# A change to a kernel

A Trainium2 kernel in Tile. Each change is traced through the code before it is run; then its result is given, and at the end why.

## The inputs

From the reference program:

~~~python
D_MODEL = 2048
BATCH = 1
SEQ = 256
DEPTH = 1
CONV_WIDTH = D_MODEL // 2
DW_CONV_SIZE = 31
SG_WIDTH = D_MODEL // 2
SG_CHUNK = 128
SG_GROUPS = 8
SG_GROUP_DIM = SG_WIDTH // SG_GROUPS
N_HEADS = D_MODEL // 128
N_KV_GROUPS = 4
HEADS_PER_GROUP = N_HEADS // N_KV_GROUPS
HEAD_DIM = D_MODEL // 32
CMP_BLOCK = 32
CMP_STRIDE = 16
CMP_HIDDEN = 4 * HEAD_DIM
SLC_BLOCK = 64
SLC_TOP_N = 16
WINDOW = 512
NSA_Q_BLOCK = 64
D_FF = 5632
FFN_CONV_SIZE = 3
A_IN = 2 * CONV_WIDTH
B_IN = 2 * SG_WIDTH
Q_IN = N_HEADS * HEAD_DIM
KV_IN = 6 * N_KV_GROUPS * HEAD_DIM
NSA_GATE_IN = 3 * N_HEADS
MERGE_IN = 3 * D_MODEL
N_IN = A_IN + B_IN + Q_IN + KV_IN + NSA_GATE_IN + MERGE_IN
EPS = 1e-6
NEG = -1e30
FORCE = 1e4
kernel_name = "hybrid_conformer_gmlp_nsa_block"
~~~

The reference program's inputs, by name, type and shape:

~~~text
x: float32 [1, 256, 2048]
norm_mix_pre: float32 [1, 2048]
norm_mix_post: float32 [1, 2048]
norm_ffn_pre: float32 [1, 2048]
norm_ffn_post: float32 [1, 2048]
w_in: float32 [1, 2048, 12848]
conv_a_w: float32 [1, 31, 1024]
conv_a_b: float32 [1, 1024]
ln_a_g: float32 [1, 1024]
ln_a_b: float32 [1, 1024]
w_a_out: float32 [1, 1024, 2048]
ln_b_g: float32 [1, 1024]
ln_b_b: float32 [1, 1024]
sg_w: float32 [1, 8, 128, 128]
sg_b: float32 [1, 8, 128]
w_b_out: float32 [1, 1024, 2048]
cmp_pe_k: float32 [1, 32, 64]
cmp_w1_k: float32 [1, 32, 64, 256]
cmp_w2_k: float32 [1, 256, 64]
cmp_pe_v: float32 [1, 32, 64]
cmp_w1_v: float32 [1, 32, 64, 256]
cmp_w2_v: float32 [1, 256, 64]
w_c_out: float32 [1, 1024, 2048]
w_o: float32 [1, 2048, 2048]
w_up: float32 [1, 2048, 11264]
ffn_conv_w: float32 [1, 3, 11264]
ffn_conv_b: float32 [1, 11264]
w_down: float32 [1, 5632, 2048]
~~~

## The kernel

This version passes the check below. Parts that the changes do not touch are left out, as marked.

~~~python
from collections import deque
from contextlib import ExitStack
import concourse.bass as bass
import concourse.tile as tile
from concourse import mybir
from concourse._compat import with_exitstack
F32 = mybir.dt.float32
R = mybir.dt.float32r
AF = mybir.ActivationFunctionType
ALU = mybir.AluOpType
AX = mybir.AxisListType
PSUM = bass.MemoryType.PSUM
D = 2048
T = 256
KT = 16
FF = 5632
NFT = FF // 128
EPS = 1e-6
EARLY = [(0, 1), (2, 3), (4, 5), (6, 7), (8, 9), (11, 12), (13, 14), (15, 16), (17, 18), (19, 20)]
LATE = []
PLAIN = [*range(22, 33), 10, 21, *range(33, NFT)]
PAIRS = EARLY + LATE
FIRST = "PPPYPPQPPYPPPQPPYPPQPPYPPQPPYPPQPP"
SECOND = "PPPRRRRWPYWPPQWPWPYGPPQPPYPPQKPYKPQKPYKBPQKK"
MADE = [(p, j) for p, steps in enumerate((FIRST, SECOND)) for j, c in enumerate(c for c in steps if c in "QY") if c == "Y"]
BA, BB, BC, BG = 2100, 2200, 2200, 2500
PR = 1000
WARM = [512] * 12 + [128] * 2
S1, S2, S3 = 6, 12, 14
TINY = 1e-30
NEG = -1e30
C_NMP, C_NFP, C_CW, C_CB, C_LG, C_LB, C_PK, C_PV, C_FW, C_FB = 0, 16, 32, 280, 288, 296, 304, 320, 336, 600
N_FP = 688
K_MK, K_CA, K_C1, K_BM, K_KM, K_RJ, K_ID, K_END = 0, 256, 288, 320, 448, 512, 516, 644
@with_exitstack
def block(ctx: ExitStack, tc: tile.TileContext, x, xf, fp, cst, rows, sgw, w1, w2, wf_a, wt_bv, wf_bu, wf_c,
          wt_vs, wf_q, wt_g, wt_p, wt_o, wf_up, wt_dn, wt_dq, out):
    nc = tc.nc
    V, S, PE, G = nc.vector, nc.scalar, nc.tensor, nc.gpsimd
    PZ = ctx.enter_context(tc.tile_pool(name="pz", bufs=1))
    P0 = ctx.enter_context(tc.tile_pool(name="p0", bufs=1))
    PH_ctx = ExitStack()
    PH = PH_ctx.enter_context(tc.tile_pool(name="ph", bufs=1, side="right"))
    PS = ctx.enter_context(tc.tile_pool(name="ps", bufs=4, space=PSUM))
    marks = set()
    PB = {}
    def banks(single, double):
        if PB:
            PB["ctx"].close()
        PB["ctx"] = ctx.enter_context(ExitStack())
        PB["pool"] = PB["ctx"].enter_context(tc.tile_pool(name=f"pb{single}{len(marks)}", bufs=single, space=PSUM))
        PB["double"] = double
    def bank(shape, name):
        return PB["pool"].tile(shape, F32, tag="bg", name=name)
    def two_banks(shape, name):
        return PB["pool"].tile(shape, F32, tag="bg2", bufs=PB["double"], name=name)
    def row(i0, n):
        return bass.AP(tensor=rows.tensor, offset=rows.offset + i0, ap=[[0, 128], [1, n]])
    bg = deque()
    debt = [0.0]
    def pump(ns):
        debt[0] = min(debt[0], 0.0) + ns if not bg else debt[0] + ns
        while bg and debt[0] > 0:
            try:
                debt[0] -= next(bg[0])
            except StopIteration:
                bg.popleft()
    uid = [0]
    behind = []
    def fetch(src, n):
        uid[0] += 1
        raw = P0.tile([128, 1024], F32, tag="wraw", bufs=5, name=f"wraw{uid[0]}")
        fetched[0] = nc.sync.dma_start(raw[:, :n], src).ins
        return raw
    fetched = [None]
    def rests(name):
        return P0.tile([128, 1152], R, tag="wlo", bufs=4, name=name)
    def spread(k):
        return k % 8 * 128 + (0, 16, 20)[(k > 0) + (k == KT - 1)]
    def split2(raw):
        hi = P0.tile([128, 1024], R, tag="whi", bufs=4, name="s" + raw.name)
        lo = rests("r" + raw.name)[:, 0:1024]
        for c in (slice(0, 512), slice(512, 1024)):
            with chained():
                a = S.activation(hi[:, c], raw[:, c], AF.Copy)
                v = V.tensor_sub(lo[:, c], raw[:, c], hi[:, c].bitcast(F32))
            chain[:] = [a.ins, v.ins]
        return hi, lo
    chain = []
    def chained():
        order = ExitStack()
        for ins in chain:
            order.enter_context(tc.issue_after(ins))
        return order
    def piece(src, n, into=None, first=None):
        raw = fetch(src, n)
        if into:
            hl = into.pop(0)
            hi, lo = hl[:, 0], hl[:, 1]
        else:
            hi = P0.tile([128, 1024], R, tag="whi", bufs=4, name=f"whi{uid[0]}")
            lo = rests(f"wlo{uid[0]}")
        with ExitStack() as order:
            if behind:
                for ins in behind.pop(0):
                    order.enter_context(tc.issue_after(ins))
            else:
                order.enter_context(tc.high_priority(offset=int(PR)))
            S.activation(hi[:, :n], raw[:, :n], AF.Copy)
            if first is None:
                V.tensor_sub(lo[:, :n], raw[:, :n], hi[:, :n].bitcast(F32))
            else:
                apart(lo, raw, hi, first)
        return hi, lo
    def apart(lo, raw, hi, first, do=None):
        for a, b, to in ((0, 128, 0), (128, 1024, 144)) if first else ((0, 896, 16), (896, 1024, 916)):
            x = (lo[:, to:to + b - a], raw[:, a:b], hi[:, a:b].bitcast(F32))
            if do:
                do(V, V.tensor_sub, *x)
            else:
                V.tensor_sub(*x)
    def granule(src, feat=False):
        return [piece(src[:, a:a + 1024], 1024, first=not a if feat else None) for a in (0, 1024)]
    def ftile(src, mov):
        hs = granule(src, True)
        ps = PS.tile([128, 2, T], F32, tag="acc", name=f"ps{uid[0]}")
        mm_f(ps, hs, mov)
        return ps
    def mm_f(ps, ws, mov):
        for run in lumps(ps, ws, mov):
            run()
    def lumps(ps, ws, mov, t=None):
        ts = slice(0, T) if t is None else slice(t * 128, t * 128 + 128)
        n = 8 * len(ws)
        m = 8 if n > 8 else 7
        def h(ks):
            for k in ks:
                c = (k % 8) * 128
                ins = PE.matmul(ps[:, :, ts], lhsT=ws[k // 8][0][:, c:c + 128], rhs=mov[:, k, :, ts],
                                start=(k == 0 and not t), stop=(k == n - 1), skip_group_check=t is not None).ins
            return ins
        def l(ks):
            for k in ks:
                c = spread(k)
                ins = PE.matmul(ps[:, 1, ts], lhsT=ws[k // 8][1][:, c:c + 128], rhs=mov[:, k, 0, ts], start=False,
                                stop=False, skip_group_check=True).ins
            return ins
        return [lambda: h(range(m)), lambda: l(range(n)), lambda: h(range(m, n))]
    pe_last = [None]
    def in_line(work, *args):
        with tc.issue_after(pe_last[0]):
            pe_last[0] = work(*args)
    def mm_t(ps, xh, xl, hi, lo, first, last):
        PE.matmul(ps, lhsT=xh, rhs=hi, start=first, stop=False)
        PE.matmul(ps, lhsT=xh, rhs=lo, start=False, stop=False)
        return PE.matmul(ps, lhsT=xl, rhs=hi, start=False, stop=last).ins
    def until(name):
        while name not in marks:
            try:
                debt[0] -= next(bg[0])
            except StopIteration:
                bg.popleft()
    def mark(name):
        marks.add(name)
        yield 0
    T1 = {}
    def fsum(ps, dst, scale=1.0, rb=None):
        t1 = T1["pool"].tile([128, T], F32, tag="q", bufs=T1["bufs"], name=f"t1_{uid[0]}")
        with tc.high_priority(offset=int(PR)):
            S.activation(t1, ps[:, 1], AF.Copy)
            V.tensor_add(t1 if rb is not None else dst, ps[:, 0], t1)
            if rb is not None:
                V.scalar_tensor_tensor(dst, t1, scale, rb, op0=ALU.mult, op1=ALU.mult)
    act_last = [None]
    def rsqrt(pool, var, n, nm):
        if n == T:
            y, t = q1("rsy" + nm), q1("rst" + nm)
        else:
            y = pool.tile([128, n], F32, tag=f"rs_y{n}", bufs=2, name="rsy" + nm)
            t = pool.tile([128, n], F32, tag=f"rs_t{n}", bufs=2, name="rst" + nm)
        act_last[0] = S.activation(y, var, AF.Sqrt).ins
        V.reciprocal(y, y)
        V.tensor_mul(t, y, y)
        V.scalar_tensor_tensor(t, t, -0.5, var, op0=ALU.mult, op1=ALU.mult)
        V.scalar_tensor_tensor(y, t, 1.5, y, op0=ALU.add, op1=ALU.mult)
        return y
    fps = PZ.tile([128, N_FP], F32, name="fps")
    idn = PH.tile([128, 128], F32, name="idn")
    P1c = ExitStack()
    P1 = P1c.enter_context(tc.tile_pool(name="p1", bufs=1))
    T1["pool"], T1["bufs"] = P1, 12
    def q1(name, shape=(128, T)):
        return P1.tile(list(shape), F32, tag="q", bufs=12, name=name)
    def s16(pool, shape, dt, name):
        return pool.tile(shape, dt, tag="s16", bufs=1 if pool is P0 else 3, name=name)
    def s8(shape, dt, name):
        return P1.tile(shape, dt, tag="s8", bufs=4, name=name)
    xt = s16(P1, [128, KT, T], F32, "xt")
    raws = []
    def xin(a, b, queue=nc.sync):
        with ExitStack() as after:
            if a >= 4:
                after.enter_context(tc.issue_after(fetched[0]))
            fetched[0] = queue.dma_start(xt[:, a:b], xf[:, a:b]).ins
    xin(0, 1, S)
    S.dma_start(fps[:, 0:C_CW], fp[:, 0:C_CW])
    xin(1, 2, S)
    raws.append(fetch(wt_bv[0, :, 0:512], 512))
    nc.sync.dma_start(raws[0][:, 512:], wt_bv[0, :, 512:])
    raws.append(fetch(wt_bv[1], 1024))
    for k in range(2, 5):
        if k % 2 == 0:
            xin(k, k + 2)
        raws.append(fetch(wt_bv[k], 1024))
    warm = PZ.tile([128, 1], F32, name="warm")
    G.memset(warm, 1.0)
# ... lines 217 to 219 left out
    wz = P1.tile([128, 512], mybir.dt.bfloat16, tag="q", bufs=12, name="wz")
    G.memset(wz, 1.0)
    wp0 = PS.tile([128, 512], F32, tag="acc", name="warm0")
    for n in WARM:
        PE.matmul(wp0[:, 0:n], lhsT=wz[:, 0:128], rhs=wz[:, 0:n], start=True, stop=True)
    cs = P1.tile([128, K_END - 128], F32, name="cs")
    ones = P1.tile([128, 128], F32, name="ones")
    G.memset(ones, 1.0 / 1024)
    def diag(r, nm):
        dg = q1(f"dg{nm}", (128, 128)) if nm[0] == "h" else small(f"dg{nm}", (128, 128))
        return dg, V.tensor_scalar(dg, ident, r, None, op0=ALU.mult).ins
    def norm1(parts, nm, n=1):
        v = PZ.tile([128, n], F32, tag=f"ssv{n}", bufs=4, name="ssv" + nm)
        V.reduce_sum(v, parts, axis=AX.X)
        variance[0] = V.tensor_scalar(v, v, 1.0 / D, EPS, op0=ALU.mult, op1=ALU.add).ins
        return rsqrt(PZ, v, n, nm)
    variance = [None]
    junk = P0.tile([128, 512], mybir.dt.bfloat16, name="junk")
    hT = PH.tile([128, KT, 2, T], R, tag="hT", name="hT")
    PH.tile([128, 120], F32, name="fill")
    def enter(k):
        w = fps[:, C_NMP + k:C_NMP + k + 1]
        with chained():
            a = S.activation(hT[:, k, 0], xt[:, k], AF.Copy, scale=w)
            v = V.scalar_tensor_tensor(hT[:, k, 1], xt[:, k], w, hT[:, k, 0].bitcast(F32), op0=ALU.mult,
                                       op1=ALU.subtract)
        chain[:] = [a.ins, v.ins]
    sq = s8([128, 4, T], F32, "sq")
    def square(k):
        i = k % 3 + 1 if k else 0
        with chained():
            a = S.activation(sq[:, i], xt[:, k], AF.Square)
            if k:
                v = V.tensor_add(sq[:, 0], sq[:, 0], sq[:, i])
                chain[:] = [a.ins, v.ins]
# ... lines 255 to 257 left out
    rh = P1.tile([128, 2], F32, name="rh")
# ... lines 259 to 263 left out
    def tables(i):
        if i == 0:
            nc.sync.dma_start(fps[:, C_CW:], fp[:, C_CW:])
            G.tensor_scalar(fps[:, C_CW:C_CB], fps[:, C_CW:C_CB], 0.5, None, op0=ALU.mult)
        elif i == 1:
            nc.sync.dma_start(cs, cst[:, 0:K_END - 128])
        elif i == 2:
            nc.sync.dma_start(rgb.rearrange("p a n -> p (a n)"), row(4096, 2048))
        elif i == 4:
            nc.sync.dma_start(rsg[:, 0], sgw)
            for g in range(8):
                G.affine_select(rsg[:, 0, g], rsg[:, 0, g], pattern=[[1, 128]], compare_op=ALU.is_ge, fill=0.0,
                                base=0, channel_multiplier=-1)
        elif i == 5:
            nc.sync.dma_start(rsg[:, 1].rearrange("p g t -> p (g t)"), row(6144, 1024))
    def rms_sum():
        ssp = bank([128, 2], "ssp")
        for t in range(2):
            in_line(lambda: PE.matmul(ssp[:, t:t + 1], lhsT=sq[:, 0, t * 128:t * 128 + 128], rhs=ones[:, 0:1],
                                      start=True, stop=True).ins)
        with tc.high_priority(offset=int(PR)):
            v = PZ.tile([128, 2], F32, tag="ssv2", bufs=4, name="ssvx")
            V.tensor_scalar(v, ssp, 1024.0 / D, EPS, op0=ALU.mult, op1=ALU.add)
            r0 = rsqrt(PZ, v, 2, "x")
            V.tensor_scalar(rh, r0, 0.5, None, op0=ALU.mult)
            return r0, [diag(r0[:, t:t + 1], f"h{t}")[0] for t in range(2)]
    def rms_all(dgs):
        rbp = bank([128, T], "rbp")
        for t in range(2):
            in_line(lambda: PE.matmul(rbp[:, t * 128:t * 128 + 128], lhsT=ones, rhs=dgs[t], start=True, stop=True).ins)
        with tc.high_priority(offset=int(PR)):
            S.activation(rb, rbp, AF.Copy, scale=1024.0)
    parts = []
    for k in range(2):
        enter(k)
        parts.append(split2(raws[k]))
    pv = {(cb, t): PS.tile([128, 512], F32, tag="acc", name=f"pv{cb}_{t}") for cb in range(2) for t in range(2)}
    tss = [slice(t * 128, t * 128 + 128) for t in range(2)]
    for k in range(KT):
        for j, cb in ((k, 0), (k, 1)) if k < 14 else ((14, 0), (15, 0)) if k == 15 else ():
            hi, lo = parts[j]
            c = slice(cb * 512, cb * 512 + 512)
            if k:
                for t in range(2):
                    ops = (pv[cb, t], hT[:, j, 0, tss[t]], hT[:, j, 1, tss[t]], hi[:, c], lo[:, c], False, j == KT - 1)
                    if k < 13:
                        mm_t(*ops)
                    elif (k, cb, t) == (13, 0, 0):
                        pe_last[0] = mm_t(*ops)
                    else:
# ... lines 314 to 322 left out
        if n < KT:
            if n >= 5:
                if n in (6, 8, 10):
                    xin(*{6: (6, 8), 8: (8, 12), 10: (12, 16)}[n])
                raws.append(fetch(wt_bv[n], 1024))
            enter(n)
            parts.append(split2(raws[n]))
            with tc.issue_after(fetched[0]):
                if n == 5:
                    nc.sync.dma_start(idn, cst[:, K_ID:K_ID + 128])
                elif n >= 9:
                    tables(n - 9)
        if k >= 4:
# ... lines 336 to 340 left out
    def gelus(cb):
        for t in range(2):
            with tc.high_priority(offset=int(PR)):
                S.activation(vb[:, t, cb * 512:cb * 512 + 512], pv[cb, t], AF.Gelu, scale=r0[:, t:t + 1])
# ... lines 345 to 352 left out
    def lnb_gen():
        mv = P1.tile([128, 2, 2], F32, name="mv")
        st = P1.tile([128, 2, 2, 6], F32, name="bst")
# ... lines 356 to 360 left out
        var = P1.tile([128, 2], F32, name="bvar")
# ... lines 362 to 364 left out
        for t in range(2):
            V.tensor_scalar(vb[:, t], vb[:, t], mv[:, t, 0:1], r[:, t:t + 1], op0=ALU.subtract, op1=ALU.mult)
            yield 600
            for c in range(2):
# ... lines 369 to 373 left out
                yield 600
    bg.append(lnb_gen())
    bg.append(mark("vb"))
    G.memset(hb[:, :, 0:30], 0.0)
    At = s16(P1, [128, 8, 2, T], R, "At")
    def conv_gen(i):
        js = (2 * i, 2 * i + 1)
        def w(j, k):
            return fps[:, C_CW + j * 31 + k:C_CW + j * 31 + k + 1]
        for j in js:
            S.activation(ca[:, j], hb[:, j, 30:286], AF.Identity, bias=fps[:, C_CB + j:C_CB + j + 1],
                         scale=w(j, 30))
        for k in range(30):
            for j in js:
                V.scalar_tensor_tensor(ca[:, j], hb[:, j, k:k + T], w(j, k), ca[:, j], op0=ALU.mult,
                                       op1=ALU.add)
                yield 400
    def lna_gen():
        def total(acc, nm):
            ps = bank([128, T], "lnp" + nm)
            PE.matmul(ps, lhsT=ones, rhs=acc, start=True, stop=True)
            return ps
# ... lines 396 to 431 left out
    BUDGET = BA
    for j in range(8):
# ... lines 434 to 442 left out
        if j % 2:
            bg.append(conv_gen(j // 2))
        pump(BUDGET)
    bg.append(lna_gen())
    bg.append(mark("A"))
    BUDGET = BB
    ub = s8([128, 8, T], F32, "ub")
    Bt_box = {}
    def sg_gen(gi):
        ps = bank([128, 2, 128], f"psg{gi}")
        for t in range(2):
            PE.matmul(ps[:, t], lhsT=vb[:, t, gi * 128:gi * 128 + 128], rhs=rsg[:, 0, gi], start=True, stop=True)
        f = q1(f"sgf{gi}", (128, 2, 128))
        V.tensor_add(f, ps, rsg[:, 1, gi][:, None, :].to_broadcast([128, 2, 128]))
        u = ub[:, gi]
        V.tensor_mul(u, u, f.rearrange("p a t -> p (a t)"))
        yield 740
        Bt = Bt_box["t"]
        S.activation(Bt[:, gi, 0], u, AF.Copy)
        V.tensor_sub(Bt[:, gi, 1], u, Bt[:, gi, 0].bitcast(F32))
        yield 350
    Bt_box["t"] = s16(P1, [128, 8, 2, T], R, "Bt")
# ... lines 465 to 475 left out
    BUDGET = BC
# ... lines 477 to 481 left out
    kcb = P1.tile([128, 2, 32], F32, name="kcb")
    vbd = P1.tile([128, 2, 4, 128], F32, name="vbd")
# ... lines 484 to 490 left out
    def cmp_prep(kv):
# ... lines 492 to 494 left out
        for c in range(4):
            tmp = q1(f"bt{kv}{c}", (128, 4, 4, 16))
            G.memset(tmp[:, :, :, 15], 0.0)
            for i in range(4):
                jj = 4 * c + i
                V.tensor_scalar(tmp[:, i, :, 0:15], kd_t[:, kv, :, 2 * jj:2 * jj + 225:16], pe[:, jj:jj + 1], None,
                                op0=ALU.add)
                yield 150
            tf = tmp.rearrange("p i g n -> p i (g n)")
            S.activation(bk[:, 4 * c:4 * c + 4, 0], tf, AF.Copy)
            V.tensor_sub(bk[:, 4 * c:4 * c + 4, 1], tf, bk[:, 4 * c:4 * c + 4, 0].bitcast(F32))
            yield 350
    def cmp_gen(kv):
# ... lines 508 to 528 left out
        hid = P1.tile([128, 2, 64], F32, tag="hid", bufs=2, name=f"hid{kv}")
        for h in range(2):
            th = P1.tile([128, 64], F32, tag="hth", bufs=2, name=f"hth{kv}{h}")
# ... lines 532 to 556 left out
    sel = P1.tile([128, 64], F32, name="sel")
    with tc.issue_after(fetched[0]):
        V.tensor_add(sel, idn[:, 0:64], idn[:, 64:128])
    for kv in range(2):
        bg.append(cmp_prep(kv))
        bg.append(cmp_gen(kv))
    kkv = s8([128, 2, 1024], F32, "kkv")
    kk = kkv[:, 0].rearrange("p (g b t) -> p g b t", g=2, b=2)
# ... lines 565 to 569 left out
    gsg = P1.tile([128, 2, 48], F32, name="gsg")
    pvs = [[PS.tile([128, 304 if b == 0 else 256], F32, tag="acc", name=f"pvs{t}{b}") for b in range(2)]
           for t in range(2)]
    for b, (w, each, a0) in enumerate(((304, 3, 0), (256, 4, KT * 304))):
        for k0 in range(0, KT, each):
            ks = range(k0, min(k0 + each, KT))
            hi, lo = piece(wt_vs[:, a0 + k0 * w:a0 + (ks[-1] + 1) * w], len(ks) * w)
            for i, k in enumerate(ks):
                c = slice(i * w, i * w + w)
                for t in range(2):
                    ts = slice(t * 128, t * 128 + 128)
                    mm_t(pvs[t][b], hT[:, k, 0, ts], hT[:, k, 1, ts], hi[:, c], lo[:, c], k == 0, k == KT - 1)
            pump(BUDGET * len(ks) * w / 2240)
        for t in range(2):
            with tc.high_priority(offset=int(PR)):
# ... lines 585 to 588 left out
    V.tensor_scalar(gsgf, gsgf, 1.0, 0.5, op0=ALU.add, op1=ALU.mult)
# ... lines 590 to 595 left out
    def cmp_attn(qt):
# ... lines 597 to 603 left out
        m = P1.tile([128, 16], F32, tag="cm", name=f"cm{qt}")
        def bc(a):
            return a[:, None, :].to_broadcast([128, 16, 16])
        def bi(a):
            return a[:, :, None].to_broadcast([128, 16, 16])
        V.tensor_add(e, psf, bc(cs[:, K_CA + qt * 16:K_CA + qt * 16 + 16]))
        V.reduce_max(m, e, axis=AX.X)
# ... lines 611 to 615 left out
        V.reduce_sum(m, e, axis=AX.X)
        V.tensor_scalar(m, m, TINY, None, op0=ALU.max)
# ... lines 618 to 629 left out
    def in_turns(work):
        last = None
        for out, lhsT, rhs, start, stop in work:
            with ExitStack() as order:
                if last is not None:
                    order.enter_context(tc.issue_after(last))
                last = PE.matmul(out, lhsT=lhsT, rhs=rhs, start=start, stop=stop, skip_group_check=True).ins
    half = [slice(0, 64), slice(64, 128)]
    class Unit:
        def __init__(self, qt, gg, br):
            self.at = qt, gg, br
            self.nm = f"{qt}{gg}{br}"
        def scores(self):
# ... lines 643 to 649 left out
            m = self.m = P1.tile([128, 2, 8], F32, tag="am", bufs=2, name="am" + self.nm)
# ... lines 651 to 707 left out
    def attn():
        units = [Unit(qt, gg, br) for qt in range(2) for gg in range(2) for br in range(2)]
        yield from units[0].scores()
        for n, u in enumerate(units):
            if n + 1 < len(units):
                yield from units[n + 1].scores()
            yield from u.weights()
            if u.at[2] == 0:
                O = bank([128, 4, 128], "O" + u.nm)
            yield from u.values(O)
    for qt in range(2):
        bg.append(cmp_attn(qt))
    def alloc_C():
        Ct_box["t"] = s16(P1, [128, 8, 2, T], R, "Ct")
        Ct_box["ep"] = s16(P1, [128, 2, 2, 4, T], F32, "ep")
        banks(2, 1)
        yield 0
    def single():
        banks(4, 0)
        yield 0
    bg.append(alloc_C())
    bg.append(attn())
    bg.append(single())
    bg.append(mark("C"))
    BUDGET = BG
    mac = s16(P0, [128, 2, D], F32, "mac")
    mix = {}
    made = tc.dram_tile([max(len(MADE), 1), 128, 2560], F32, name="made")
    def weight_sums(quads, room):
        for n in quads:
            p, j = MADE[n]
            y = room(n)
            L, U = slice(0, 512), slice(512, 1024)
# ... lines 741 to 759 left out
    MIXER = min(len(MADE), 8)
    making, now = weight_sums(range(MIXER), lambda n: P1.tile([128, 2560], F32, tag="wsum", name=f"wsum{n}")), [None]
    def branch(bi, act_of):
        for cb in range(4):
            pg = [PS.tile([128, 512], F32, tag="acc", name=f"pg{bi}{cb}{t}") for t in range(2)]
# ... lines 765 to 786 left out
            py = [PS.tile([128, 512], F32, tag="acc", name=f"py{bi}{cb}{t}") for t in range(2)]
# ... lines 788 to 816 left out
            if bi == 2:
                bg.append(mix_gen(cb))
            pump(BUDGET)
    def mix_gen(cb):
        for k in range(4 * cb, 4 * cb + 4):
            pt = bank([128, T], f"pm{k}")
            for t in range(2):
                PE.transpose(pt[:, t * 128:t * 128 + 128], mac[:, t, k * 128:k * 128 + 128], ident)
            S.activation(mix["h"][:, k], pt, AF.Copy, scale=0.5)
            V.scalar_tensor_tensor(mix["l"][:, k], pt, 0.5, mix["h"][:, k].bitcast(F32), op0=ALU.mult,
                                   op1=ALU.subtract)
            yield 500
    branch(0, lambda: Bt_box["t"])
    branch(1, lambda: At)
    until("A")
    branch(2, lambda: Ct_box["t"])
    for _ in making:
        pass
# ... lines 835 to 841 left out
    ss1 = [PZ.tile([128, 4], F32, tag="ss4", bufs=3, name=f"ss1{t}") for t in range(2)]
    ss2 = PZ.tile([128, 2, 8], F32, tag="ss8", name="ss2")[:, :, 0:4]
    po = {}
    def wo(cb, p):
        return wt_o[cb * 4 + p // 2][:, (p % 2) * 1024:(p % 2) * 1024 + 1024]
    def mm_o(cb, t, p, hl, halves=(0, 1)):
        if p == 0 and 0 in halves:
            po[cb, t] = PS.tile([128, 512], F32, tag="acc", name=f"po{cb}_{t}")
        ts = slice(t * 128, t * 128 + 128)
        for i in halves:
            k = 2 * p + i
            last = mm_t(po[cb, t], mh[:, k, ts], ml[:, k, ts], hl[0][:, i * 512:i * 512 + 512],
                        hl[1][:, i * 512:i * 512 + 512], k == 0, k == KT - 1)
        return last
# ... lines 856 to 868 left out
    seq = {}
    def fixed(eng, op, *args, **kw):
        with ExitStack() as order:
            order.enter_context(tc.high_priority())
            for ins in seq.get(eng, ()):
                order.enter_context(tc.issue_after(ins))
            seq[eng] = [op(*args, **kw).ins]
    def order_of(last):
        seq[V] = seq[S] = list(last)
    def enter2(t, k):
        pt = bank([128, 128], f"ptf{t}{k}")
        ts = slice(t * 128, t * 128 + 128)
        tr = PE.transpose(pt, y1[:, t, k * 128:k * 128 + 128], ident)
        w = fps[:, C_NFP + k:C_NFP + k + 1]
        if t == 0 and k < 14:
            order_of(order2)
        fixed(S, S.activation, h2[:, k, 0, ts], pt, AF.Copy, scale=w)
        fixed(V, V.scalar_tensor_tensor, h2[:, k, 1, ts], pt, w, h2[:, k, 0, ts].bitcast(F32), op0=ALU.mult,
              op1=ALU.subtract)
        order2[:] = seq[S] + seq[V]
        return tr.ins
    order2 = []
    HELD = [(2, 5), (2, 6), (2, 7)] + [(3, p) for p in range(8)]
# ... lines 892 to 902 left out
    h2k = PH.tile([128, 4, 2, 1024], R, tag="hT", name="h2k")
    into = [h2k[:, i] for i in range(4)] + [None] * 4 + [s8([128, 2, 1024], R, f"kept{i}") for i in range(3)]
    held = []
    ws2 = [[], []]
    for (cb, p), dst in zip(HELD, into):
        held.append(piece(wo(cb, p), 1024, None if dst is None else [dst]))
        mm_o(cb, 0, p, held[-1])
        if p == 7:
# ... lines 911 to 913 left out
    for n, (cb, p) in enumerate(HELD):
        for i in range(2):
# ... lines 916 to 919 left out
            if (n, i) == (3, 1):
                h2 = PH.tile([128, KT, 2, T], R, tag="hT", name="h2T")
            k = 2 * n + i - 7
            if k == 14:
                order_of(order2)
                fixed(S, S.activation, junk, po[3, 1], AF.Square, accum_out=ss1[1][:, 3:4])
            for k in ([k] if 0 <= k < 14 else [14, 15] if k == 14 else []):
                in_line(enter2, 0, k)
                if k % 4 == 3:
                    up = wf_up[k // 8][:, k // 4 % 2 * 1024:k // 4 % 2 * 1024 + 1024]
                    if k < 15:
                        behind.append(tuple(order2))
                        ws2[k // 8].append(piece(up, 1024, first=k % 8 < 4))
                    else:
                        raw = fetch(up, 1024)
        if p == 7 and cb == 2:
            done_o(cb, 1)
    pu2 = [PS.tile([128, 2, T], F32, tag="acc", name=f"pu{f}") for f in range(2)]
    def up_hi(f, ks, t):
        ts = slice(t * 128, t * 128 + 128)
        for k in ks:
            ins = PE.matmul(pu2[f][:, :, ts], lhsT=ws2[f][k // 8][0][:, k % 8 * 128:k % 8 * 128 + 128],
                            rhs=h2[:, k, :, ts], start=(k == 0 and t == 0), stop=(k == KT - 1 and t == 1),
                            skip_group_check=True).ins
        return ins
    def up_lo(f, ks):
        for k in ks:
            ins = PE.matmul(pu2[f][:, 1], lhsT=ws2[f][k // 8][1][:, spread(k):spread(k) + 128],
                            rhs=h2[:, k, 0], start=False, stop=False, skip_group_check=True).ins
        return ins
    def residual(c):
        cc = slice(c * 512, c * 512 + 512)
        fixed(V, V.scalar_tensor_tensor, y1[:, 1, cc], y1[:, 1, cc], r1, x2[:, 1, cc], op0=ALU.mult, op1=ALU.add)
    v1 = PZ.tile([128, 1], F32, tag="ssv1", bufs=4, name="ssvo1")
    r1 = PZ.tile([128, 1], F32, tag="rs_y1", bufs=2, name="rsyo1")
    t1 = PZ.tile([128, 1], F32, tag="rs_t1", bufs=2, name="rsto1")
    fixed(V, V.reduce_sum, v1, ss1[1], axis=AX.X)
    fixed(V, V.tensor_scalar, v1, v1, 1.0 / D, EPS, op0=ALU.mult, op1=ALU.add)
    fixed(S, S.activation, r1, v1, AF.Sqrt)
    hi, lo = P0.tile([128, 1024], R, tag="whi", bufs=4, name="whilast"), rests("wlolast")
    fixed(S, S.activation, hi, raw, AF.Copy)
    ws2[1].append((hi, lo))
    fixed(V, V.reciprocal, r1, r1)
    fixed(V, V.tensor_mul, t1, r1, r1)
    fixed(V, V.scalar_tensor_tensor, t1, t1, -0.5, v1, op0=ALU.mult, op1=ALU.mult)
    fixed(V, V.scalar_tensor_tensor, r1, t1, 1.5, r1, op0=ALU.add, op1=ALU.mult)
    quarter = [range(4 * c, 4 * c + 4) for c in range(4)]
    in_line(up_hi, 0, range(KT), 0)
    in_line(up_hi, 1, range(12), 0)
    for c in range(4):
# ... lines 970 to 974 left out
        if c == 0:
            residual(2)
            fixed(V, V.tensor_mul, y1[:, 1, 1536:], po[3, 1], rw[:, 1536:])
            in_line(up_hi, 1, range(12, KT), 0)
        elif c == 1:
            residual(3)
            apart(lo, raw, hi, False, fixed)
        if c:
            for f in range(2):
                in_line(up_hi, f, quarter[c - 1], 1)
        for f in range(2):
            in_line(up_lo, f, quarter[c])
    for f in range(2):
        in_line(up_hi, f, quarter[3], 1)
    P1c.close()
    P2 = ctx.enter_context(tc.tile_pool(name="p2", bufs=1))
    P2b_ctx = ExitStack()
    sums_of = [P2.tile([128, 2, 5, 3, 128], R, name="se")]
    early = [P2.tile([128, 11 * T], F32, tag=tag, bufs=4, name="made" + tag) for tag in ("gh", "gl")]
    gh = [P2.tile([128, 11, T], R, tag="gh", bufs=4, name=f"gh{i}") for i in range(4)]
    gl = [P2.tile([128, 11, T], R, tag="gl", bufs=4, name=f"gl{i}") for i in range(4)]
    P2b = P2b_ctx.enter_context(tc.tile_pool(name="p2b", bufs=1))
    T1["pool"], T1["bufs"] = P2b, 2
    def small(name, shape=(128, T), dt=F32):
        return P2b.tile(list(shape), dt, tag="fa", bufs=5, name=name)
    rb2 = junk.bitcast(F32)
    now[0] = junk
    ones2 = small("ones2", (128, 128))
    G.memset(ones2, 1.0)
    raw = [fetch(wf_up[2][:, a:a + 1024], 1024) for a in (0, 1024)]
    hs = []
    for i in range(2):
        hi, lo = P0.tile([128, 1024], R, tag="whi", bufs=4, name=f"whif2{i}"), rests(f"wlof2{i}")
        fixed(S, S.activation, hi, raw[i], AF.Copy)
        apart(lo, raw[i], hi, not i, fixed)
        hs.append((hi, lo))
    with ExitStack() as order:
        order.enter_context(tc.high_priority())
        for ins in seq[V] + seq[S]:
            order.enter_context(tc.issue_after(ins))
        junk3 = small("junk3", (128, 512), mybir.dt.bfloat16)
        for t in range(2):
            for c in range(4):
                xc = y1[:, t, c * 512:c * 512 + 512]
                if c % 2:
                    V.scalar_tensor_tensor(junk3, xc, 1.0, xc, op0=ALU.mult, op1=ALU.mult,
                                           accum_out=ss2[:, t, c:c + 1])
                else:
                    S.activation(junk, xc, AF.Square, accum_out=ss2[:, t, c:c + 1])
        r2 = norm1(ss2, "f", 2)
    kept_y = tc.dram_tile([128, 2, D], F32, name="kept_y")
    for t in range(2):
        G.dma_start(kept_y[:, t], y1[:, t])
    sums_of.append(s16(P0, [128, 2, 5, 3, 128], R, "se2"))
    def sums_at(j):
        return sums_of[j // 5][:, 0, j % 5], sums_of[j // 5][:, 1, j % 5]
    making = [weight_sums(range(MIXER + x, len(MADE), 2), lambda n: early[(n - MIXER) % 2]) for x in range(2)]
    pu2.append(PS.tile([128, 2, T], F32, tag="acc", name="pu2"))
    for run in lumps(pu2[2], hs, h2):
        in_line(run)
    rbp2 = bank([128, T], "rbp2")
    with tc.issue_after(pe_last[0]):
        for t in range(2):
            PE.matmul(rbp2[:, t * 128:t * 128 + 128], lhsT=ones2, rhs=diag(r2[:, t:t + 1], f"f{t}")[0], start=True,
                      stop=True)
    S.activation(rb2, rbp2, AF.Copy)
    H1, H2 = slice(0, 128), slice(128, T)
    def g2(k, ts):
        return gh[k // 11][:, k % 11, ts], gl[k // 11][:, k % 11, ts]
    def loose(eng, op, *args, **kw):
        return op(*args, **kw)
    def sums(st, a0, a1, k0, dst, do=loose):
        h, l = g2(k0, H2)
        do(V, V.tensor_add, st[:, 1], a0[:, H2], a1[:, H2])
        do(V, V.tensor_sub, st[:, 2], st[:, 1], a0[:, H1])
        do(V, V.tensor_sub, st[:, 3], a1[:, H1], st[:, 2])
        do(S, S.activation, dst[0], st[:, 1:4], AF.Copy)
        do(V, V.tensor_sub, st[:, 0], a0[:, H1], a0[:, H2])
        do(S, S.activation, h, st[:, 0], AF.Copy)
        do(V, V.tensor_sub, dst[1], st[:, 1:4], dst[0].bitcast(F32))
        do(V, V.tensor_sub, l, st[:, 0], h.bitcast(F32))
    for i in range(NFT):
        acc = []
        if i == 31:
            for steps in making:
                for _ in steps:
                    pass
        for v in range(2):
            f = 2 * i + v
            if (2 * i + v) % 3 == 0:
                for steps in making:
                    next(steps, None)
            with tc.issue_after(pe_last[0]):
                pu = pu2[f] if f < 3 else ftile(wf_up[f], h2)
            s = P2b.tile([128, T], F32, tag="fs", bufs=2, name=f"fs{f}")
            fsum(pu, s, rb=rb2)
            now[0] = s
            a = small(f"fa{f}")
            w = [fps[:, C_FW + f * 3 + k:C_FW + f * 3 + k + 1] for k in range(3)]
            S.activation(a, s, AF.Identity, bias=fps[:, C_FB + f:C_FB + f + 1], scale=w[2])
            V.scalar_tensor_tensor(a[:, 1:T], s[:, 0:T - 1], w[1], a[:, 1:T], op0=ALU.mult, op1=ALU.add)
            V.scalar_tensor_tensor(a[:, 2:T], s[:, 0:T - 2], w[0], a[:, 2:T], op0=ALU.mult, op1=ALU.add)
            acc.append(a)
        S.activation(acc[0], acc[0], AF.Silu)
        V.tensor_mul(acc[0], acc[0], acc[1])
        ts = H1 if i in [k for k, _ in EARLY] else slice(0, T)
        h, l = g2(i, ts)
        S.activation(h, acc[0][:, ts], AF.Copy)
        V.tensor_sub(l, acc[0][:, ts], h.bitcast(F32))
        for j, (k0, k1) in enumerate(EARLY):
            if i == k0:
                first = acc[0]
            elif i == k1:
                st = P2b.tile([128, 4, 128], F32, tag="st", name=f"st{j}")
                sums(st, first, acc[0], k0, sums_at(j))
    P2b_ctx.close()
    PH_ctx.close()
    P2c = ctx.enter_context(tc.tile_pool(name="p2c", bufs=1))
    P2d = ctx.enter_context(tc.tile_pool(name="p2d", bufs=1, side="right"))
    res = P2d.tile([128, 2, D], F32, name="res")
    gain = P2d.tile([128, 1024], F32, name="gain")
    ss3 = PZ.tile([128, 2, 8], F32, tag="ss8", name="ss3")
    G.memset(ss3, 0.0)
    nc.sync.dma_start(gain, row(2048, 1024))
    order_of(())
    def high(hi, x):
        fixed(S, S.activation, hi, x, AF.Copy)
    def rest(lo, x, hi):
        fixed(V, V.tensor_sub, lo, x, hi.bitcast(F32))
    def cycle(makers):
        n = [0]
        def take(name, *args):
            n[0] += 1
            return makers[(n[0] - 1) % len(makers)](name, *args)
        return take
    def spare(x):
        return lambda name, dt=R: P2d.tile([128, 1024], dt, tag=f"y{x}", name=name)
    def extra(x):
        return lambda name, dt=R: P2c.tile([128, 1024], dt, tag=f"x{x}", name=name)
    def tagged(tag, bufs, dtype):
        return [lambda name, dt=dtype: P0.tile([128, 1024], dt, tag=tag, bufs=bufs, name=name)] * bufs
    raws_of = cycle(tagged("wraw", 5, F32) + [spare(2)])
    whi = cycle(tagged("whi", 4, R) + [spare(0)])
    wlo = cycle([lambda name, dt=R: rests(name)[:, 0:1024]] * 4 + [spare(1)])
    scratch = cycle([extra(0)] + [extra(1)])
    count = [0]
    def load(src, n=1024):
        count[0] += 1
        to = raws_of(f"u{count[0]}", F32)
        nc.sync.dma_start(to[:, :n], src)
        return to
    def split(x, into=None):
        hi, lo = into or (whi(f"h{count[0]}"), wlo(f"l{count[0]}"))
        high(hi, x)
        rest(lo, x, hi)
        return hi, lo
    def weights(src, into=None):
        return split(load(src), into)
    def fourth(tag):
        return P2c.tile([128, 512], R, tag=tag, name=f"{tag}_{count[0]}")
    class Pair:
        def __init__(self, p):
            self.p = p
            main = [PS.tile([128, 512], F32, tag="acc", name=f"pd{p}a{i}") for i in range(4)]
            side = [bank([128, 512], f"pd{p}b{i}") for i in range(4)]
            if not p:
                main, side = side, main
            self.c = [main[0:2], main[2:4]]
            self.p1, self.p5, self.p6, self.p7 = side
            self.begun, self.left = set(), {}
        def mm(self, bank, a, w, last=False):
            first = id(bank) not in self.begun
            self.begun.add(id(bank))
            for j, (x, y) in enumerate(((0, 0), (0, 1), (1, 0))):
                ins = PE.matmul(bank, lhsT=a[x], rhs=w[y], start=first and j == 0, stop=last and j == 2).ins
            return ins
        def plain(self, i):
            hi, lo = weights(wt_dn[self.p, i])
            for n in range(2):
                c = slice(n * 512, n * 512 + 512)
                for t in range(2):
                    in_line(self.mm, self.c[t][n], g2(PLAIN[i], (H1, H2)[t]), (hi[:, c], lo[:, c]),
                            self.p == 0 and i == len(PLAIN) - 1)
        def quad(self, j):
            if (self.p, j) in MADE:
                m = made[MADE.index((self.p, j))]
                b, a, t = (weights(x) for x in (wt_dq[self.p, j][:, 0:1024], m[:, 0:1024], m[:, 1024:2048]))
                return self.seven(j, b, a, t, split(load(m[:, 2048:], 512)[:, 0:512], (fourth("h4"), fourth("l4"))))
            b, a = (load(wt_dq[self.p, j][:, x:x + 1024]) for x in (0, 1024))
            L, U = slice(0, 512), slice(512, 1024)
            t = scratch(f"t{self.p}{j}", F32)
            (hb, lb), (ha, la), (ht, lt) = ((whi(f"h{x}{self.p}{j}"), wlo(f"l{x}{self.p}{j}")) for x in "bat")
            h4, l4 = fourth("h4"), fourth("l4")
            high(hb, b)
            fixed(V, V.tensor_sub, t[:, L], b[:, L], a[:, U])
            fixed(V, V.tensor_sub, a[:, U], a[:, U], a[:, L])
            high(ha, a)
            rest(lb, b, hb)
            fixed(V, V.tensor_sub, t[:, U], b[:, L], a[:, U])
            high(ht, t)
            rest(la, a, ha)
            fixed(V, V.tensor_sub, b[:, U], b[:, U], t[:, U])
            high(h4, b[:, U])
            rest(lt, t, ht)
            rest(l4, b[:, U], h4)
            self.seven(j, (hb, lb), (ha, la), (ht, lt), (h4, l4))
        def seven(self, j, b, a, t, f):
            k0, k1 = PAIRS[j]
            last = j == len(PAIRS) - 1
            L, U = slice(0, 512), slice(512, 1024)
            sh, sl = sums_at(j)
            s1, s2, s4 = ((sh[:, i], sl[:, i]) for i in range(3))
            for bank_, act, (h, l), c in (
                    (self.c[0][1], s4, b, L), (self.c[0][0], g2(k1, H1), b, U),
                    (self.p1, g2(k0, H1), a, L), (self.p5, s1, a, U),
                    (self.p7, g2(k0, H2), t, L), (self.p6, s2, t, U),
                    (self.c[1][0], g2(k1, H2), f, L)):
                side = any(bank_ is x for x in (self.p1, self.p5, self.p6, self.p7))
                in_line(self.mm, bank_, act, (h[:, c], l[:, c]), last and side)
        def at(self, t, n):
            x = (2 * self.p + n) * 512
            return res[:, t, x:x + 512]
        def combine(self):
            fixed(S, S.activation, self.at(0, 0), self.p1, AF.Copy)
            fixed(V, V.tensor_add, self.at(1, 0), self.p6, self.at(0, 0))
            fixed(V, V.tensor_add, self.at(0, 1), self.p5, self.at(1, 0))
            fixed(V, V.tensor_add, self.at(1, 1), self.p7, self.at(0, 1))
            fixed(V, V.tensor_add, self.at(1, 0), self.p7, self.at(1, 0))
        def result(self, t, n, do):
            r, col = self.at(t, n), 2 * self.p + n
            do(V, V.tensor_add, r, self.c[t][n], r)
            do(S, S.activation, junk, r, AF.Square, accum_out=ss3[:, t, col:col + 1])
        def result2(self, t, n):
            r, col, ps = self.at(t, n), 2 * self.p + n, self.c[t][n]
            a, b = slice(0, 256), slice(256, 512)
            V.tensor_add(r[:, a], ps[:, a], r[:, a])
            S.activation(junk[:, a], r[:, a], AF.Square, accum_out=ss3[:, t, col:col + 1])
            V.tensor_add(r[:, b], ps[:, b], r[:, b])
            V.scalar_tensor_tensor(junk[:, b], r[:, b], 1.0, r[:, b], op0=ALU.mult, op1=ALU.mult,
                                   accum_out=ss3[:, t, col + 1:col + 2])
        def weigh(self, t, n, do=loose):
            do(V, V.tensor_mul, self.at(t, n), self.at(t, n), gain[:, n * 512:n * 512 + 512])
    def keep():
        n = len(kept)
        into = None
        if n < SECOND.count("K") - 2:
            kt = P2.tile([128, 11, T], R, tag=("gh", "gl")[n % 2], bufs=4, name=f"kept{n}")
            into = [kt[:, 4 * x:4 * x + 4].rearrange("p b c -> p (b c)") for x in range(2)]
        k = SECOND.count("P") + n
        kept.append((PLAIN[k], weights(wt_dn[1, k], into)))
    first, kept = Pair(0), []
    i = j = n = 0
    for c in FIRST:
        if c == "P":
            first.plain(i)
            i += 1
        else:
            first.quad(j)
            j += 1
    first.combine()
    second = Pair(1)
    i = j = n = 0
    for c in SECOND:
        if c == "P":
            second.plain(i)
            i += 1
        elif c == "R":
            first.result(n // 2, n % 2, fixed)
            n += 1
        elif c == "W":
            first.weigh((n - 4) // 2, n % 2, fixed)
            n += 1
        elif c == "G":
            nc.sync.dma_start(gain, row(3072, 1024))
        elif c == "B":
            yb = s16(P0, [128, 2, D], F32, "yb")
            for t in range(2):
                G.dma_start(yb[:, t], kept_y[:, t])
        elif c == "K":
            keep()
        else:
            second.quad(j)
            j += 1
    second.combine()
    P2d.tile([128, 120], F32, name="fill2")
    for t in range(2):
        for n in range(2):
            c = slice(n * 512, n * 512 + 512)
            for k, (hi, lo) in kept:
                in_line(second.mm, second.c[t][n], g2(k, (H1, H2)[t]), (hi[:, c], lo[:, c]), k == PLAIN[-1])
            if n:
                S.activation(warm, ss3[:, 0, 2:3], AF.Sqrt)
            if t and n:
                second.result2(t, n)
            else:
                second.result(t, n, loose)
            if not n:
                second.weigh(t, n)
        r3 = norm1(ss3[:, t], f"d{t}")
        with tc.issue_after(variance[0]):
            second.weigh(t, 1)
        for c in range(4):
            for x, w in ((c * 512, 512),) if c < 3 or t == 0 else ((1536, 256), (1792, 256)):
                cc = slice(x, x + w)
                V.scalar_tensor_tensor(res[:, t, cc], res[:, t, cc], r3, yb[:, t, cc], op0=ALU.mult, op1=ALU.add)
                nc.sync.dma_start(out[t, :, cc], res[:, t, cc])
def _layout(inp):
    import numpy as np
    c = np.ascontiguousarray
    f32 = np.float32
    g = {k: np.asarray(v) for k, v in inp.items()}
    w_in = g["w_in"][0]
    def feat(w, cols):
        k = w.shape[0] // 128
        w = w[:, cols].reshape(k, 128, -1, 128)
        return c(w.transpose(2, 1, 0, 3)).reshape(w.shape[2], 128, k * 128)
    def tok(w, cols):
        k = w.shape[0] // 512
        w = w[:, cols].reshape(k, 4, 128, -1, 512)
        return c(w.transpose(3, 0, 2, 1, 4)).reshape(w.shape[3] * k, 128, 2048)
    def pm(a, n):
        a = a.reshape(-1, n, 128)
        return a.transpose(2, 1, 0).reshape(128, -1)
    ar = np.arange
    a_cols = np.concatenate([np.concatenate([ar(128) + 128 * i, ar(128) + 1024 + 128 * i]) for i in range(8)])
    q_cols = np.concatenate([4096 + ar(64) + 64 * (4 * (2 * gg + r) + j)
                             for gg in range(2) for j in range(4) for r in range(2)])
    kv = 5120
    c_cols = np.concatenate([kv + ar(256), kv + 256 + ar(256), kv + 512 + ar(256), kv + 1024 + ar(256)])
    n_cols = 6656 + (ar(16)[None, :] * 3 + ar(3)[:, None]).reshape(-1)
    vs_cols = np.concatenate([kv + 768 + ar(256), n_cols, kv + 1280 + ar(256)])
    wt_vs = w_in[:, vs_cols].reshape(16, 128, 560).transpose(1, 0, 2)
    wt_vs = np.concatenate([wt_vs[:, :, 0:304].reshape(128, -1), wt_vs[:, :, 304:].reshape(128, -1)], axis=1)
    up_cols = np.concatenate([np.concatenate([ar(128) + 128 * i, FF + ar(128) + 128 * i]) for i in range(NFT)])
    c_rows = q_cols - 4096
    wt_p = np.concatenate([tok(w, slice(None)) for w in
                           (g["w_b_out"][0], g["w_a_out"][0], g["w_c_out"][0][c_rows])])
    m0 = 6704
    g_cols = np.concatenate([m0 + 2048 + ar(2048), m0 + ar(2048), m0 + 4096 + ar(2048)])
    def halves(a):
        a = a.reshape(16, 2, 64, *a.shape[2:])
        return c(a.swapaxes(0, 1).swapaxes(1, 2)).reshape(128, 16, *a.shape[3:])
    w1 = np.stack([halves(g["cmp_w1_k"][0]), halves(g["cmp_w1_v"][0])])
    w1 = w1.reshape(2, 128, 4096)
    w2 = np.stack([g["cmp_w2_k"][0], g["cmp_w2_v"][0]]).reshape(2, 2, 128, 64)
    w2 = w2.transpose(2, 0, 1, 3)
    w2 = np.concatenate([w2, w2], axis=3)
    def paired(a):
        return a[..., up_cols]
    fp = np.concatenate([
        pm(g["norm_mix_pre"][0], 16), pm(g["norm_ffn_pre"][0], 16), pm(g["conv_a_w"][0], 8),
        pm(g["conv_a_b"][0], 8), pm(g["ln_a_g"][0], 8), pm(g["ln_a_b"][0], 8),
        halves(g["cmp_pe_k"][0]), halves(g["cmp_pe_v"][0]),
        pm(paired(g["ffn_conv_w"][0]), 2 * NFT), pm(paired(g["ffn_conv_b"][0]), 2 * NFT)], axis=1)
    rows = np.concatenate([g["norm_mix_post"][0], g["norm_ffn_post"][0], g["ln_b_g"][0], g["ln_b_b"][0],
                           g["sg_b"][0].reshape(-1)])
    dn = g["w_down"][0].reshape(NFT, 128, 2, 2, 512).transpose(2, 0, 3, 1, 4)
    plain = c(dn[:, PLAIN].transpose(0, 1, 3, 2, 4)).reshape(2, len(PLAIN), 128, 1024)
    k0, k1 = [k for k, _ in PAIRS], [k for _, k in PAIRS]
    quads = np.concatenate([dn[:, k1, 1], dn[:, k1, 0], dn[:, k0, 0], dn[:, k0, 1]], axis=3)
    cst = np.zeros((128, K_END), f32)
    p = ar(128)
    cst[:, K_ID:K_ID + 128] = np.eye(128)
    cst[:, K_MK + 128:K_MK + 256] = np.where(p[None, :] <= p[:, None], 0.0, NEG)
    n = ar(16)
    for qt in range(2):
        ok = (16 * n[None, :] + 31 <= qt * 128 + p[:, None]) & (n[None, :] < 15)
# ... lines 1342 to 1355 left out
def kernel(**inputs):
# ... lines 1357 to 1362 left out
    for name, a in lay.items():
        arrays[f"in_{name}_dram"] = a
        args.append(nc.dram_tensor(f"in_{name}_dram", a.shape, mybir.dt.from_np(a.dtype), kind="ExternalInput").ap())
    args.append(nc.dram_tensor("out_0_dram", (2, 128, D), F32, kind="ExternalOutput").ap())
# ... lines 1367 to 1371 left out
~~~

## The check

Each version is built for the chip and then run in the instruction-level simulator with its race detector on. The run must end, and the outputs must be finite and agree with the reference within bounds. A version can fail by a data race, a semaphore race, a deadlock, NaN or inf, wrong values, a read of memory that it has not written, or a refusal by the build. The simulator fills memory that was never written with NaN and refuses most reads of bytes that still belong to an earlier tile. Tile gives a tile its slot at its first write; tiles of one tag take their slots in the order in which the code first writes them, while other ready work may be reordered; a deadlock over slots is found when the kernel is built. The race detector takes semaphore waits and drains, with what follows from them, as order. Queue order serves between TensorE's matmuls and transposes, except in the row-tile case below; on another engine it does not order a compute instruction's write after an earlier compute instruction's read, whatever the distance. It also counts as data races, when nothing orders them, two engines on one PSUM bank and 32-partition quadrant, reads included; two matmuls from different row tiles of one tiling mode into one bank and quadrant; and two Pool instructions in which different Q7 cores both read or both write the same 16 partitions, the cores being counted from each operand's start partition. A wait on an engine's compute instruction covers its earlier compute instructions. Most reads of SBUF or PSUM bytes last written under another tensor's name are refused, padding included.

## Change 1, to the kernel above

~~~diff
--- before.py
+++ after.py
@@ -17,11 +17,11 @@
 NFT = FF // 128
 EPS = 1e-6
 EARLY = [(0, 1), (2, 3), (4, 5), (6, 7), (8, 9), (11, 12), (13, 14), (15, 16), (17, 18), (19, 20)]
-LATE = []
-PLAIN = [*range(22, 33), 10, 21, *range(33, NFT)]
+LATE = [(22, 23), (24, 25), (26, 27)]
+PLAIN = [*range(28, 33), 10, 21, *range(33, NFT)]
 PAIRS = EARLY + LATE
-FIRST = "PPPYPPQPPYPPPQPPYPPQPPYPPQPPYPPQPP"
-SECOND = "PPPRRRRWPYWPPQWPWPYGPPQPPYPPQKPYKPQKPYKBPQKK"
+FIRST = "PPPYPLYPQPLYPQPYPLYPQPYPQPYPQPYPPP"
+SECOND = "PPPRRRRWYWPWYWPYGPYPYPYPYKYPKYPKYPKBQYKK"
 MADE = [(p, j) for p, steps in enumerate((FIRST, SECOND)) for j, c in enumerate(c for c in steps if c in "QY") if c == "Y"]
 BA, BB, BC, BG = 2100, 2200, 2200, 2500
 PR = 1000
@@ -1093,6 +1093,7 @@
     P2d = ctx.enter_context(tc.tile_pool(name="p2d", bufs=1, side="right"))
     res = P2d.tile([128, 2, D], F32, name="res")
     gain = P2d.tile([128, 1024], F32, name="gain")
+    sums_of.append(P2c.tile([128, 2, len(LATE), 3, 128], R, name="sl"))
     ss3 = PZ.tile([128, 2, 8], F32, tag="ss8", name="ss3")
     G.memset(ss3, 0.0)
     nc.sync.dma_start(gain, row(2048, 1024))
@@ -1113,10 +1114,10 @@
         return lambda name, dt=R: P2c.tile([128, 1024], dt, tag=f"x{x}", name=name)
     def tagged(tag, bufs, dtype):
         return [lambda name, dt=dtype: P0.tile([128, 1024], dt, tag=tag, bufs=bufs, name=name)] * bufs
-    raws_of = cycle(tagged("wraw", 5, F32) + [spare(2)])
-    whi = cycle(tagged("whi", 4, R) + [spare(0)])
-    wlo = cycle([lambda name, dt=R: rests(name)[:, 0:1024]] * 4 + [spare(1)])
-    scratch = cycle([extra(0)] + [extra(1)])
+    raws_of = cycle(tagged("wraw", 5, F32) + [spare(0)])
+    whi = cycle(tagged("whi", 4, R))
+    wlo = cycle([lambda name, dt=R: rests(name)[:, 0:1024]] * 4)
+    scratch = cycle([extra(0)])
     count = [0]
     def load(src, n=1024):
         count[0] += 1
@@ -1214,6 +1215,13 @@
                                    accum_out=ss3[:, t, col + 1:col + 2])
         def weigh(self, t, n, do=loose):
             do(V, V.tensor_mul, self.at(t, n), self.at(t, n), gain[:, n * 512:n * 512 + 512])
+    def late(j):
+        k0, k1 = LATE[j]
+        tmp = scratch(f"sums{j}", F32)
+        a = tmp[:, 0:512].rearrange("p (k t) -> p k t", k=2)
+        gi, gk = divmod(k0, 11)
+        fixed(V, V.tensor_add, a, gh[gi][:, gk:gk + 2].bitcast(F32), gl[gi][:, gk:gk + 2].bitcast(F32))
+        sums(tmp[:, 512:].rearrange("p (s t) -> p s t", s=4), a[:, 0], a[:, 1], k0, sums_at(len(EARLY) + j), fixed)
     def keep():
         n = len(kept)
         into = None
@@ -1228,6 +1236,9 @@
         if c == "P":
             first.plain(i)
             i += 1
+        elif c == "L":
+            late(n)
+            n += 1
         else:
             first.quad(j)
             j += 1
~~~

### Trace

1. The hunks, in order.
 - `LATE` gets three pairs, `PLAIN` loses 22..27, and `FIRST` and `SECOND` are rewritten. `PAIRS`, `MADE`, the extent of `made`, and the order of plain, quad and keep steps follow.
 - `sums_of.append(P2c.tile([128, 2, len(LATE), 3, 128], R, name="sl"))`: a new SBUF tile in p2c.
 - `raws_of` uses `spare(0)`; `whi` and `wlo` lose their spares (4 slots each); `scratch` has one tag, x0.
 - `late(j)`: new V and S work on gh, gl, x0 and sl.
 - `FIRST` loop: `L` calls `late(n)`.

2. Counts. `PLAIN` has 5 + 2 + 11 = 18 entries; `PAIRS` has 10 + 3 = 13. `FIRST` splits as PPP Y P L Y P Q P L Y P Q P Y P L Y P Q P Y P Q P Y P Q P Y PPP: P = 18, L = 3, and quads Y Y Q Y Q Y Y Q Y Q Y Q Y = 13. The last character is P with i = 17, so the stop flag of `plain` falls on the last plain step. The third L comes before the seventh quad (j = 6), well before j = 10. `FIRST` is consistent.

3. `SECOND` splits as PPPRRRRW, YWPWYWPYG, PYPYPYPYK, YPKYPKYPK, BQYKK. P = 3 + 2 + 4 + 3 = 12 and K = 1 + 3 + 2 = 6, so all 18 plain entries are covered; R = 4, W = 4. Quads: 3 + 4 + 3 + 2 = 12. There are 13 pairs, so j runs 0 to 11 and `PAIRS[12]` = (26, 27) is never multiplied for p = 1. `last = j == len(PAIRS) - 1` is then never true in the second Pair. The second half of the down projection would lack rows 26 and 27.

4. Made sums. `MADE` has 8 entries from `FIRST` and 11 from `SECOND`: 19. `MIXER` is 8, which leaves n = 8..18. `early[(n - MIXER) % 2]` keeps each generator on one tile, since it steps by 2. The body of `weight_sums` is left out. Does `early` block `gh[3]`? Tag gh has 4 bufs: early, gh0, gh1 and gh2 take the slots, and gh3 is first written at i = 33. `if i == 31:` drains both generators, so every access to `early` precedes that write. This closes.

5. Space. p2c before: x0, x1 (8192) and h4, l4 (4096) = 12288 bytes per partition. After: x0 4096, h4 and l4 4096, sl 2·3·3·128·4 = 9216, in all 17408, so +5120. p2d loses y1 and y2: −8192. The net is −3072 bytes; no growth in the total.

6. Operands of `late`. `tmp` is [128, 1024] fp32. `a` is [128, 2, 256] over 512 elements, and the other 512 form [128, 4, 128]. For k0 = 22, 24, 26, `divmod(k0, 11)` gives gi = 2 and gk = 0, 2, 4: inside the tile. `gh[gi][:, gk:gk + 2]` was written over all of T at i = 22..27, since `ts = H1 if i in [k for k, _ in EARLY]` does not apply to them. `sums_at(10..12)` gives `sums_of[2]`, index 0..2; the list holds se, se2 and sl in that order. The destination [128, 3, 128] matches `st[:, 1:4]`. All operands are in SBUF.

7. Does `sums` overwrite data still needed? It writes g2(k0, H2) with a0[H1] − a0[H2], and both inputs come from `tmp`, a copy made first. `seven` then reads g2(k0, H2) as that difference, the same as for EARLY pairs. No plain step reads 22..27. The new access is sound, and it makes gh2 and gl2 live until the quads j ≥ 10.

8. Spares and slots. A made quad needs three `whi` (b, a, t) plus h4 from `fourth`; 4 slots cover it. Scratch x0 is shared by `late` and an unmade quad's `t`; both use it up within their own step. This closes.

9. `keep` takes its tiles from P2: `kt = P2.tile([128, 11, T], R, tag=("gh", "gl")[n % 2], bufs=4, name=f"kept{n}")` for n < 6 − 2 = 4. So kept0 and kept2 need slots of tag gh, kept1 and kept3 of tag gl. When those are requested, the four gh slots hold gh0 (k 0..10), gh1 (11..21), gh2 (22..32) and gh3 (33..43). Which are dead at each K?

10. The order with j: Y0 and Y1 among the W steps, Y2, G, P Y3, P Y4, P Y5, P Y6, K0, Y7 P K1, Y8 P K2, Y9 P K3, B, Q10, Y11, K4, K5.
 - At K0: gh0 serves pairs 0..4 and k = 10 (`PLAIN[5]`, the sixth P). Both are done, so kept0 can take gh0's slot.
 - At K1: kept1 takes gl0's slot likewise.
 - At K2: kept2 needs a second gh slot. kept0 is held until the closing loop `for k, (hi, lo) in kept:`. gh1 is still to be read by j = 9, since `PAIRS[9]` = (19, 20) and 19 // 11 = 1. gh2 is to be read by j = 10 and 11, (22, 23) and (24, 25). gh3 is to be read by `PLAIN[11]` and by all the kept entries (idx 12..17 are k = 38..43). No slot is free.

11. Could kept2's write simply wait for gh1 while quad 9 goes ahead? The first write to kept2 is `high(hi, x)` in `split`, that is `fixed(S, S.activation, hi, x, AF.Copy)`. `fixed` puts each instruction behind the previous one by `tc.issue_after(ins)` through `seq[eng]`. Quad 9 is made, so its `split` calls also use `high` through `fixed`, later in the same S chain. Its matmuls read those outputs, and they are the last readers of gh1. So kept2's first write waits for gh1's release, the release waits for quad 9's matmuls, those wait for quad 9's highs, and these are chained behind kept2's first write. That is a cycle.

12. Why the kernel before the change does not meet it: there `PLAIN` began with 22..32, so gh2 was read only by the first 11 plain steps. Its `SECOND` runs more than 11 P before the third K, so gh2 was free there and kept2 had a slot. Moving 22..27 into quads j = 10..12 takes that slot away, and the K steps still precede quad 9.

13. Weighing. The slot cycle of steps 10 and 11 holds on every schedule, because the S chain fixes the order, and it is found when the kernel is built. The missing thirteenth quad of step 3 is a second fault, but it could show only in a run that the cycle prevents. The forecast is a deadlock over the gh slots at kept2.

Verdict before the run: it deadlocks (chance of passing: 3 in 100).

### Result

The version deadlocked.

~~~text
DeadlockException: Deadlock detected!
Tile yb_15012 (needed by I-15013, InstDMACopy from kernel.py::1263) is waiting for a slot of tag 's16' of pool 'p0' (bufs=1); all of that tag's slots are held by se2_8118.
Tile u120_15067 (needed by I-15068, InstDMACopy from kernel.py::1125) is waiting for a slot of tag 'y0' of pool 'p2d' (bufs=1); all of that tag's slots are held by u114_14962.
Tile kept2_14939 (needed by I-14942, InstActivation from kernel.py::875) is waiting for a slot of tag 'gh' of pool 'p2' (bufs=4); all of that tag's slots are held by gh1_8070, gh2_8071, gh3_8072, kept0_14803.
Tile u116_15008 (needed by I-15009, InstDMACopy from kernel.py::1125) is waiting for a slot of tag 'wraw' of pool 'p0' (bufs=5); all of that tag's slots are held by u110_14940, u111_14944, u112_14950, u113_14956, u115_14989.
If the tiles on a line above must be live at the same time, raise bufs= for their tag or give some of them another tag.
  line 1378, in kernel: with tile.TileContext(nc, schedule_with_timeline_sim=True) as tc:
~~~

## Trying a fix

Steps 10 and 11 found it: kept2_14939 waits for tag gh while gh1_8070, gh2_8071, gh3_8072 and kept0_14803 hold all four slots. The third K must follow the tenth quad. Step 3's missing thirteenth quad, hidden behind the deadlock, has to be supplied in `SECOND` too.

~~~diff
--- before.py
+++ after.py
@@ -22,5 +22,5 @@
 PAIRS = EARLY + LATE
 FIRST = "PPPYPLYPQPLYPQPYPLYPQPYPQPYPQPYPPP"
-SECOND = "PPPRRRRWYWPWYWPYGPYPYPYPYKYPKYPKYPKBQYKK"
+SECOND = "PPPRRRRWYWPWYWPYGPYPYPYPYKYPKYPYPKKBQYQKK"
 MADE = [(p, j) for p, steps in enumerate((FIRST, SECOND)) for j, c in enumerate(c for c in steps if c in "QY") if c == "Y"]
 BA, BB, BC, BG = 2100, 2200, 2200, 2500
~~~

Quads 0 to 9 and entry 21 now precede the third K, so kept2 and kept3 can take the slots of gh1 and gl1. The string holds 12 P, 6 K, 13 quads and 4 W. The added Q leaves `MADE` at 19 and reuses x0, h4 and l4 in turn; no tile is added. The run behind the deadlock, with `late` and its new space, remains untested. Chance of passing: 77 in 100.

The patched version passed the check.

The run confirms that the patch cures the deadlock and passes with the thirteenth quad; it was not run on a chip. Neither the reordering nor the added Q was tested alone. "no tile is added" is false: the Q creates tiles, though in existing tags. What it gives up is the third K's place ahead of quad 9. `keep` could instead give kept2 its own tile, at 8192 bytes per partition, room for which is not shown.

## Why change 1 failed

The rule, from the `fixed` chain and the message: a slot must be released by work that does not stand behind its next writer. The yb line is likely a consequence, since `se2` serves quads 5 to 9; the lines for wraw and y0 are likely consequences too. Before the change `gh2` had lost its last reader by the third K, and that protected kept2's write. A second rule: each half of the down projection has to multiply every entry of `PAIRS`.

On a chip. The build stops while the instructions are being ordered, so no program exists and nothing reaches a chip.

The trace in hindsight. Steps 10 and 11 decided it, and both hold.

Step 12 has one false phrase, "the K steps still precede quad 9": only K0, K1 and K2 do; K3, K4 and K5 follow it.

Step 3's second fault recounts correctly. It was never reached, because the build stopped first; the patched version has 13 quads, so it lacks that fault.

Step 4 leaned on `weight_sums`, whose body is left out, and said so. The result settles that no other free `gh` slot existed.

To carry over. When work is moved between plain and quad steps, list for each K step that takes a `gh` or `gl` slot (here the first four) which tiles of that tag still have readers later in the string, and check that one slot has all its readers earlier than the chained write, which may then wait for them; count the quads against `PAIRS` too.
